# A change to a kernel

A Trainium2 kernel in Tile. Each change is traced through the code before it is run; then its result is given, and at the end why.

## The inputs

From the reference program:

~~~python
D_MODEL = 1024
BATCH = 1
SEQ = 256
DEPTH = 2
D_FF = 2816
DEEPNORM_ALPHA = (2.0 * DEPTH) ** 0.25
DEEPNORM_BETA = (8.0 * DEPTH) ** -0.25
LN_EPS = 1e-5
RMS_EPS = 1e-6
CONV_K = 4
GDN_QK_HEADS = 4
GDN_V_HEADS = 8
GDN_DK = 128
GDN_DV = 128
GDN_CHUNK = 64
GDN_QK_W = GDN_QK_HEADS * GDN_DK
GDN_V_W = GDN_V_HEADS * GDN_DV
GDN_CONV_DIM = 2 * GDN_QK_W + GDN_V_W
SSD_D_INNER = D_MODEL
SSD_HEADDIM = 64
SSD_HEADS = SSD_D_INNER // SSD_HEADDIM
SSD_GROUPS = 2
SSD_STATE = 128
SSD_CHUNK = 128
SSD_CONV_DIM = SSD_D_INNER + 2 * SSD_GROUPS * SSD_STATE
HYB_IN = GDN_CONV_DIM + GDN_V_W + 2 * GDN_V_HEADS + SSD_D_INNER + SSD_CONV_DIM + SSD_HEADS
HYB_OUT = GDN_V_W + SSD_D_INNER
NSA_HEADS = 16
NSA_GROUPS = 2
NSA_DK = 64
NSA_DV = 64
ROPE_DIM = NSA_DK // 4
ROPE_THETA = 500000.0
CMP_LEN = 32
CMP_STRIDE = 16
CMP_HIDDEN = 256
SEL_LEN = 64
SEL_TOPK = 8
SEL_LOCAL = 2
FORCE_SCORE = 1e4
WINDOW = 512
Q_BLOCK = 128
kernel_name = 'hybrid_gdn_ssd_nsa_macaron_deepnorm'
~~~

The reference program's inputs, by name, type and shape:

~~~text
x: float32 [1, 256, 1024]
positions: int32 [1, 256]
ln_g: float32 [2, 3, 1024]
ln_b: float32 [2, 3, 1024]
ffn_w_in: float32 [2, 2, 1024, 5632]
ffn_w_out: float32 [2, 2, 2816, 1024]
hyb_w_in: float32 [1, 1024, 5664]
gdn_conv_w: float32 [1, 4, 2048]
gdn_a_log: float32 [1, 8]
gdn_dt_bias: float32 [1, 8]
gdn_norm_w: float32 [1, 128]
ssd_conv_w: float32 [1, 4, 1536]
ssd_conv_b: float32 [1, 1536]
ssd_a_log: float32 [1, 16]
ssd_dt_bias: float32 [1, 16]
ssd_d: float32 [1, 16]
ssd_norm_w: float32 [1, 1024]
hyb_w_out: float32 [1, 2048, 1024]
nsa_w_in: float32 [1, 1024, 1840]
nsa_cmp_pos: float32 [1, 2, 32, 64]
nsa_cmp_w1: float32 [1, 2, 2048, 256]
nsa_cmp_w2: float32 [1, 2, 256, 64]
nsa_w_out: float32 [1, 1024, 1024]
~~~

## The kernel

This version passes the check below. Parts that the changes do not touch are left out, as marked.

~~~python
import math
from contextlib import ExitStack
import numpy as np
import concourse.bass as bass
import concourse.tile as tile
from concourse import mybir
F32 = mybir.dt.float32
F32R = mybir.dt.float32r
I32 = mybir.dt.int32
AF = mybir.ActivationFunctionType
OP = mybir.AluOpType
AX = mybir.AxisListType.X
AX2 = mybir.AxisListType.XY
PSUM = bass.MemoryType.PSUM
P = 128
T = 256
D = 1024
KD = D // P
DFF = 2816
ALPHA = (2.0 * 2) ** 0.25
LN_EPS = 1e-5
RAW, M4 = 4, 36
# ... lines 23 to 28 stand in the diff
KEPT = ("L", "G")
SHARE = {"tensor": 1.0}
NSA_SB = (("acc",), ("acc", "ps"), ("ps",), ("ps",))
FIRST_BASE, FIRST_STEP, FIRST_X = 36, (2, 2), 1024
CATCH = 1
W_HYB, W_NSA = (60.0, 140.0, 25.0, 40.0, 15.0), (70.0, 60.0, 40.0, 20.0)
KEEP_WARM = 5500
def H3(t, h):
    return t.rearrange("p (h t) -> p h t", h=h)
DEBUG = None
TRACE = None
class Tl:
    def __init__(self, tag, shape, dtype, name, stream, quota, space):
        self.tag, self.shape, self.dtype, self.name = tag, list(shape), dtype, name
        self.stream, self.quota, self.space = stream, quota, space
        self.real = None
        self.acc = []
        self.left = 0
        self.end = 0.0
        self.order = None
        self.slot_free = None
    def view(self):
# ... lines 51 to 53 left out
        return V(self, (), 0, self.shape[0], np.arange(n, dtype=np.int32).reshape(self.shape[1:]), self.dtype)
class V:
    def __init__(self, t, chain, p0, p1, ids, dtype):
        self.t, self.chain, self.p0, self.p1, self.ids, self.dtype = t, chain, p0, p1, ids, dtype
    @property
    def shape(self):
        return [self.p1 - self.p0] + list(self.ids.shape)
    def _new(self, step, ids, p0=None, p1=None, dtype=None):
        return V(self.t, self.chain + (step,), self.p0 if p0 is None else p0, self.p1 if p1 is None else p1, ids,
                 dtype or self.dtype)
    def __getitem__(self, key):
        k = key if isinstance(key, tuple) else (key,)
        a, b, st = k[0].indices(self.p1 - self.p0)
        assert st == 1
        return self._new(("get", key), self.ids[k[1:]], self.p0 + a, self.p0 + b)
    def rearrange(self, pat, **sizes):
        def toks(s):
            out, cur = [], None
            for w in s.replace("(", " ( ").replace(")", " ) ").split():
                if w == "(":
                    cur = []
                elif w == ")":
                    out.append(cur)
                    cur = None
                elif cur is None:
                    out.append([w])
                else:
                    cur.append(w)
            return out
        left, right = (toks(s) for s in pat.split("->"))
        assert left[0] == right[0] and len(left[0]) == 1
        dims = {}
        for grp, n in zip(left[1:], self.ids.shape, strict=True):
            known = 1
            free = None
            for w in grp:
                if w in sizes:
                    dims[w] = sizes[w]
                    known *= sizes[w]
                else:
                    assert free is None
                    free = w
            if free is not None:
                dims[free] = n // known
        names = [w for g in left[1:] for w in g]
        x = self.ids.reshape([dims[w] for w in names])
        x = x.transpose([names.index(w) for g in right[1:] for w in g])
        shape = []
        for g in right[1:]:
            n = 1
            for w in g:
                n *= dims[w]
            shape.append(n)
# ... lines 107 to 112 stand in the diff
        x = self.t.real
        for s in self.chain:
            if s[0] == "get":
                x = x[s[1]]
            elif s[0] == "re":
# ... lines 118 to 123 stand in the diff
class Op:
    __slots__ = ("eng", "fn", "args", "kw", "idx", "prio", "cost", "table", "deps", "succ", "ndep", "ready", "start",
                 "end", "alloc", "dense", "alts", "tiles", "nbytes", "quad", "port")
class Plan:
    SEM = 150.0
    LAT = {"tensor": dict(tensor=0.0, vector=197.0, scalar=197.0, gpsimd=224.0, sync=250.0),
           "vector": dict(tensor=202.0, vector=127.0, scalar=165.0, gpsimd=155.0, sync=120.0),
           "scalar": dict(tensor=217.0, vector=152.0, scalar=131.0, gpsimd=170.0, sync=150.0),
           "gpsimd": dict(tensor=203.0, vector=100.0, scalar=150.0, gpsimd=112.0, sync=150.0)}
    LATE = 84.0
    SWITCH = 1300.0
    def __init__(self):
        self.ops = []
        self.tiles = []
        self.base = 0
# ... lines 139 to 141 left out
    def tile(self, tag, shape, dtype, name, stream="", quota=None, space="SB"):
        t = Tl(tag, shape, dtype, name, stream, quota, space)
        self.tiles.append(t)
        return t.view()
    def add(self, eng, fn, args, kw, alts=None):
        op = Op()
        op.eng, op.fn, op.args, op.kw, op.idx = eng, fn, args, kw, len(self.ops)
        op.prio = op.idx + self.base
# ... lines 150 to 155 left out
        for n, a in enumerate(args):
            if isinstance(a, V):
                (writes if n == 0 else reads).append(a)
        for k, a in kw.items():
            if isinstance(a, V):
                (writes if k == "accum_out" else reads).append(a)
# ... lines 162 to 194 left out
    def price(self, op, eng, fn, args, kw):
        def n(a):
            return a.ids.size
        ps = lambda a: isinstance(a, V) and a.t.space == bass.MemoryType.PSUM
        if eng == "tensor":
# ... lines 200 to 202 left out
            N, M = r.ids.size, l.ids.size
# ... lines 204 to 212 left out
        N = n(args[0]) if isinstance(args[0], V) else n(args[1])
        if isinstance(args[1] if len(args) > 1 else None, V):
            N = max(N, n(args[1]))
# ... lines 216 to 260 left out
    def order(self, caps):
        ops = self.ops
        for op in ops:
# ... lines 264 to 272 left out
            op.dense = op.eng == "tensor" and op.args[1].dtype == F32R and op.args[2].ids.size >= 256
            op.table = self.TABLES.get(getattr(op.args[2], "name", str(op.args[2])) if op.fn == "activation" else "")
        queues = {}
        for t in sorted((t for t in self.tiles if t.order is not None), key=lambda t: t.order):
            queues.setdefault((t.tag, t.stream), []).append(t)
# ... lines 278 to 291 left out
        order = []
        left = len(ops)
        def pending_before(tag, stream, idx):
            for k, q in queues.items():
                if k[0] == tag and k[1] != stream and k[1] not in KEPT and heads[k] < len(q) and q[heads[k]].order < idx:
                    return True
            return False
        def release_ready(op):
            for e in [op.eng] + [a[0] for a in (op.alts or [])]:
                ready[e].append(op)
        def try_alloc(key):
            q = queues[key]
            while heads[key] < len(q):
                t = q[heads[key]]
                wait = blocked[key].get(id(t))
                if not wait:
                    return
                fs = free_slots[t.tag]
                if not fs:
                    return
                if t.quota is not None:
                    small, big = t.quota
                    lim = small if pending_before(t.tag, t.stream, t.order) else big
                    if live[key] >= lim:
                        return
                i = min(range(len(fs)), key=lambda j: fs[j])
                t.slot_free = fs.pop(i)
                live[key] += 1
                heads[key] += 1
                del blocked[key][id(t)]
                granted.append(t)
                for op in wait:
# ... lines 324 to 334 left out
        def deps_done(op):
            for t in list(op.alloc or []):
# ... lines 337 to 339 left out
            if op.alloc:
                for t in op.alloc:
                    blocked[(t.tag, t.stream)].setdefault(id(t), []).append(op)
# ... lines 343 to 349 left out
        while left:
            best = None
            for e in engs:
# ... lines 353 to 358 left out
                for op in lst:
                    r = op.ready
                    pen = self.SWITCH if e == "scalar" and op.table and op.table != table else 0.0
                    st = (r if r > f else f)
# ... lines 363 to 368 left out
                    elif op.port and port > st:
                        st = port
# ... lines 371 to 379 left out
            st = key[0] + pen
# ... lines 381 to 385 left out
            eng, fn, args, kw = alt or (op.eng, op.fn, op.args, op.kw)
# ... lines 387 to 455 left out
        self.plan, self.idx = plan, idx
    def __enter__(self):
        self.plan.gate = self.idx
    def __exit__(self, *a):
        self.plan.gate = None
class K:
# ... lines 462 to 468 left out
    def one(self, shape, name, dtype=F32, bufs=1):
        tag = "c_" + name
        self.caps.setdefault(tag, (bufs, "SB"))
        return self.plan.tile(tag, shape, dtype, name, stream="")
    def sm(self, shape, name, bufs=1, dtype=F32):
        n = 1
        for s in shape[1:]:
            n *= s
        if self.arena is None or self.arena[1] + n > 1024:
            self.arena = [self.m4(1024, "arena"), 0]
        t, o = self.arena
        self.arena[1] += n
        v = t[:shape[0], o:o + n]
        if dtype != F32:
            v = v.bitcast(dtype)
        if len(shape) > 2:
            names = "abcdef"[:len(shape) - 1]
            v = v.rearrange(f"p ({' '.join(names)}) -> p {' '.join(names)}", **dict(zip(names, shape[1:])))
        return v
    def m4(self, n, name, stream="M", dtype=F32):
        quota = QUOTAS[stream]
        return self.plan.tile("m4", [P, 1024], dtype, name, stream=stream, quota=quota)[:, :n]
    def pair(self, name):
        t = self.plan.tile("cv", [P, 2 * T], F32, name)
        return t[:, :T], t[:, T:]
    def bank(self, tag):
        return self.plan.tile(tag, [P, 512], F32, tag, space=bass.MemoryType.PSUM)
    def consts(self):
        nc = self.nc
        self.ones = self.one([P, P], "ones")
        nc.gpsimd.memset(self.ones, 1.0)
        def sel(name, op, cm, cj):
            m = self.one([P, P], name)
            nc.gpsimd.affine_select(m, self.ones, pattern=[[cj, P]], compare_op=op, fill=0.0, base=0,
                                    channel_multiplier=cm)
            return m
        self.zeros = self.one([P, P], "zeros")
        nc.gpsimd.memset(self.zeros, 0.0)
        self.ident = sel("ident", OP.is_equal, 1, -1)
# ... lines 508 to 515 stand in the diff
        self.plan.add("scalar", "activation", (out, in_, AF.Copy), {}, alts=[("vector", "tensor_copy", (out, in_), {})])
    def zero(self, t):
        n = int(t.ids.size) // P
        if len(t.shape) == 3:
            t = t.rearrange("p a b -> p (a b)")
        self.nc.sync.dma_start(H3(t, n), self.zeros[:, None, :].to_broadcast([P, n, P]))
    def split(self, hi, lo, src):
        self.copy(hi, src)
        self.nc.vector.tensor_tensor(lo, src, hi.bitcast(F32), OP.subtract)
    def unit(self, srcs, parts):
        raw = self.plan.tile("raw", [P, 2048], F32, "raw", stream="W")
        for dst, src in srcs:
            self.nc.sync.dma_start(dst(raw), src)
        out = []
        for f in parts:
            v = f(raw)
            n = int(v.ids.size)
            shape = v.shape
            hi = self.m4(n, "whi", "W", F32R)
            lo = self.m4(n, "wlo", "W", F32R)
# ... lines 536 to 538 left out
            out.append((hi, lo))
# ... lines 540 to 556 left out
    def pair_weights(self, w, c0, c1, n):
        out = []
        for k0 in range(0, KD, 4):
            raw = self.plan.tile("raw", [P, 2048], F32, "raw", stream="W")
            step = FIRST_STEP[k0 // 4] if self.first else 4
            self.first = self.first and k0 == 0
            for e in range(0, 4, step):
                for g, c in enumerate((c0, c1)):
                    dst = raw[:, g * 1024 + e * n:g * 1024 + (e + step) * n]
# ... lines 566 to 573 left out
    def mm3(self, out, a, b, start, stop):
        (ah, al), (bh, bl) = a, b
        mm = self.nc.tensor.matmul
        mm(out, ah, bh, start=start, stop=False)
        mm(out, ah, bl, start=False, stop=False)
        mm(out, al, bh, start=False, stop=stop)
# ... lines 580 to 582 left out
    def transpose_half(self, x, b, h, q, scale=None, c0=None):
# ... lines 584 to 601 left out
        ps = self.bank("ps")
# ... lines 603 to 615 left out
    def weave(self, parts):
        done = [0.0] * len(parts)
        live = list(range(len(parts)))
        while live:
            o = len(self.plan.ops)
            waits = []
            for n in sorted(live, key=lambda n: done[n] / parts[n][1]):
                r = next(parts[n][0], self)
                if r is self:
                    live.remove(n)
                if r != 'wait':
                    break
                waits.append(n)
            else:
                raise RuntimeError("every part waits")
            if CATCH:
                for k in waits:
                    done[k] = max(done[k], done[n] / parts[n][1] * parts[k][1])
            done[n] += sum(self.plan.price(op, op.eng, op.fn, op.args, op.kw) * SHARE.get(op.eng, 0.0)
                           for op in self.plan.ops[o:])
        return done
# ... lines 637 to 658 left out
    def layer_norm(self, b, acc, s, gb, x, last):
        nc, V = self.nc, self.nc.vector
        g, bb = gb
        t = self.m4(D, f"h{b}", "L")
        st = self.one([P, 2, 6], "lnst", bufs=2)
# ... lines 664 to 684 left out
    def out_terms(self, acc, terms, first, last, then):
        n = len(terms)
        def go(b, f, c):
            st, w = terms[f]
            cs = slice(c * 512, (c + 1) * 512)
            self.mm3(acc[b][c], st(b), (w[0][:, cs], w[1][:, cs]), first and f == 0, last and f == n - 1)
        cut = max(0, n - self.LAG) if last else n
        for f in range(cut):
            for b in range(2):
                for c in range(2):
                    go(b, f, c)
        for b in range(2):
            for c in range(2):
                for f in range(cut, n):
                    go(b, f, c)
            if then:
                then(b)
    def accs(self):
        return [[self.bank("acc") for c in range(2)] for b in range(2)]
    def ffn(self, l, j, x, then):
# ... lines 705 to 707 left out
        acc = self.accs()
# ... lines 709 to 716 left out
        def out_mm(b, f, g, wo, cols=range(2)):
            for c in cols:
                cs = slice(c * 512, (c + 1) * 512)
# ... lines 720 to 738 left out
        for b in range(2):
            for s in range(NT):
# ... lines 741 to 751 left out
                for e in range(2):
                    if b == 0:
                        gts[2 * s + e] = gtiles(2 * s + e)
                    gh, gl = gts[2 * s + e]
# ... lines 756 to 800 left out
    def row(self, n, name, srcs):
        t = self.sm([P, n], name)
        o = 0
        for s in srcs:
            m = s.shape[-1]
            with self.late():
                self.nc.sync.dma_start(t[:, o:o + m], s.partition_broadcast(P).rearrange("p a d -> p (a d)"))
            o += m
        return t
    def level_masks(self):
        nc = self.nc
        lm = self.sm([P, 2, 32], "lm")
        for lev in (4, 5):
            n = 1 << lev
            nb = 32 // n
            for c in range(2):
                v = lm[c * 64:(c + 1) * 64, lev - 4, :].rearrange("p (j i) -> p j i", i=n)
                o = self.ones[c * 64:(c + 1) * 64, :32].rearrange("p (j i) -> p j i", i=n)
                nc.gpsimd.affine_select(v, o, pattern=[[-2 * n, nb], [0, n]], compare_op=OP.is_ge, fill=0.0,
                                        base=-n, channel_multiplier=1)
                nc.gpsimd.affine_select(v, v, pattern=[[2 * n, nb], [0, n]], compare_op=OP.is_ge, fill=0.0,
                                        base=2 * n - 1, channel_multiplier=-1)
# ... lines 823 to 825 left out
    def conv_tile(self, ps, cw, off, n, c, bias, dst):
# ... lines 827 to 830 left out
        if bias is None:
            nc.scalar.activation(cv, src, AF.Copy, scale=w(3))
        else:
            nc.scalar.activation(cv, src, AF.Identity, scale=w(3), bias=bias)
        for d in (1, 2, 3):
            nc.vector.scalar_tensor_tensor(cv[:, d:], src[:, :T - d], w(3 - d), cv[:, d:], OP.mult, OP.add)
        nc.scalar.activation(dst, cv, AF.Silu)
    def sigmoid(self, dst, src):
        V = self.nc.vector
        V.tensor_scalar(dst, src, -1.0, 87.0, OP.mult, OP.min)
# ... lines 841 to 858 stand in the diff
            for c in range(2):
                ps = self.bank("ps")
                self.proj_tok(x, b, ws[c], ps)
                self.nc.scalar.activation(zs[b][:, c * 512:(c + 1) * 512], ps, AF.Silu)
    def z_gate_steps(self, x, w_in, c0, zs, gated):
        for c in range(2):
            w = self.tok_weights(w_in, c0 + c * 512, 512)
            for b in range(2):
                ps = self.bank("ps")
                for k in range(KD):
                    self.mm3(ps, self.xb(x, b, k), w[k], k == 0, k == KD - 1)
# ... lines 870 to 873 left out
            gated.append(c)
    def hybrid(self, x, then):
        self.arena = None
        nc, i = self.nc, self.i
        V = nc.vector
# ... lines 879 to 881 left out
        two = lambda t: t.rearrange("p (h r) -> p h r", r=2)
# ... lines 883 to 888 left out
        pt = self.bank("mp")
# ... lines 890 to 906 left out
        ps = self.bank("ps")[:32, :T]
        for k in range(KD):
            self.mm3(ps, (wg[0][:, k, :], wg[1][:, k, :]), self.xk(x, k), k == 0, k == KD - 1)
        smT = self.m4(T, "smT")[:32]
        self.copy(smT, ps)
        pt = self.bank("mp")
        for b in range(2):
            nc.tensor.transpose(pt[:, b * 32:(b + 1) * 32], smT[:, b * P:(b + 1) * P], self.ident[:32, :32])
        sm = self.sm([P, 2, 32], "smg")
        self.copy(sm, H3(pt[:, :64], 2))
        nc.scalar.activation(rate, rate, AF.Exp)
# ... lines 918 to 920 left out
        V.tensor_tensor(xs, sm[:, :, 8:32], dtb[:, None, :].to_broadcast([P, 2, 24]), OP.add)
# ... lines 922 to 925 left out
        nc.scalar.activation(t1, t1, AF.Exp, scale=-1.0)
# ... lines 927 to 930 left out
        V.tensor_scalar(sp, t2, 2.0 / 19, 2.0 / 17, OP.mult, OP.add)
        for n in (15, 13, 11, 9, 7, 5, 3, 1):
            V.tensor_tensor(sp, sp, t2, OP.mult)
            V.tensor_scalar(sp, sp, 2.0 / n, None, OP.add)
        V.tensor_tensor(sp, sp, t1, OP.mult)
# ... lines 936 to 952 stand in the diff
            for n in range(0, len(dests), 2):
                w = self.unit_cols(w_in, dests[n][0] * P, 256)
                for e in range(2):
                    c, dst = dests[n + e]
                    ps = self.bank(banks[e])[:, :T]
                    yield from self.proj_steps(x, w[e], ps)
                    self.conv_tile(ps, cw, 0, 16, c, None, dst)
        for _ in gdn_conv([(4 + n, kT[:, n, :]) for n in range(4)] + [(n, qT[:, n, :]) for n in range(4)], ("ps", "acc")):
            pass
        pn = self.bank("mp")[:64, :T]
        for n, src in enumerate((kT, qT)):
            sq = H3(self.m4(1024, "sq"), 4)
            nc.scalar.activation(sq, src, AF.Square)
            for h in range(4):
                o, c = n * 4 + h, h % 2
                nc.tensor.matmul(pn[c * 32:(c + 1) * 32], one_of[:, 31 - o:63 - o], sq[:, h, :],
                                 start=n == 0 and h < 2, stop=n == 1 and h > 1, tile_position=(0, c * 32))
        snT = self.sm([64, T], "snT")
        self.copy(snT, pn)
        pn = self.bank("mp")
# ... lines 973 to 977 left out
        for c in range(2):
            V.tensor_scalar(ss.rearrange("p b n (h two) -> p two b (n h)", two=2)[:, c],
                            H3(pn[:, :128], 2)[:, :, c * 33:c * 33 + 8].rearrange("p b (o two) -> p two b o", two=2)[:, 0],
                            1e-6, None, OP.add)
        nc.gpsimd.tensor_tensor(fl(rn), fl(ss), self.mhalf.to_broadcast([P, 16]), OP.pow)
# ... lines 983 to 988 left out
        bp = self.sm([P, 2, 8], "bp")
        for b in range(2):
            V.tensor_tensor(two(bp[:, b, :]), two(beta[:, b, :]), rk2[:, b, :, None].to_broadcast([P, 4, 2]), OP.mult)
        bcT = xT = snw = None
        oT, blk, vts = [None, None], [], [None, None]
        over, turned, gated = [], [], []
        def delta():
# ... lines 996 to 1002 stand in the diff
                    nc.tensor.matmul(pq[:, h * P:(h + 1) * P], kT[:, h, tb], qT[:, h, tb], start=True, stop=True)
                kq = self.m4(1024, "kq")
                km, qm = H3(kq[:, :512], 4), H3(kq[:, 512:], 4)
                V.tensor_tensor(km, H3(pk, 4), self.m_lt[:, None, :].to_broadcast([P, 4, P]), OP.mult)
# ... lines 1007 to 1016 stand in the diff
            z5 = lambda t: t.rearrange("p (r a b h) -> p r a b h", r=16, a=2, b=2)
            a4 = lambda t: t.rearrange("p (r a c) -> p r a c", r=16, a=2)
            Z, Zt = sw[0][:, :512], sw[0][:, 512:]
            Ab, W, tmp = (sw[1][:, o:o + 256].rearrange("p (r c) -> p r c", c=16) for o in (512, 768, 0))
            self.zero(W)
            nc.gpsimd.affine_select(W, W, pattern=[[1, 16], [-1, 16]], compare_op=OP.not_equal, fill=1.0, base=0,
                                    channel_multiplier=0)
            for b in range(2):
                yield
                for Q in range(4):
                    self.copy(z5(Z)[QS[Q], :, :, b, :].rearrange("p r a h -> p h a r"),
                              blk[b]['AT'][QS[Q], :, QS[Q]].rearrange("p h (a r) -> p h a r", a=2))
# ... lines 1029 to 1031 left out
            for j in range(15):
                u = tmp[:, j + 1:, :j + 1]
                V.tensor_tensor(u, Ab[:, j + 1:, j, None].to_broadcast([P, 15 - j, j + 1]),
                                W[:, j, None, :j + 1].to_broadcast([P, 15 - j, j + 1]), OP.mult)
                V.tensor_tensor(W[:, j + 1:, :j + 1], W[:, j + 1:, :j + 1], u, OP.subtract)
                yield
            for e in range(2):
                V.tensor_scalar(a4(Z)[:, :, e, :], W, hm[:, e:e + 1], None, OP.mult)
            V.transpose(Zt, Z)
            for b, d in enumerate(blk):
                Y = H3(self.m4(1024, f"Y{b}"), 8)
                self.zero(Y)
                XT = self.m4(1024, f"XT{b}")
                X, Tt = H3(XT[:, :512], 8), H3(XT[:, 512:], 8)
                self.zero(XT[:, 512:])
                for Q in range(4):
                    self.copy(Y[QS[Q], :, QS[Q]].rearrange("p h (a r) -> p h a r", a=2),
                              z5(Zt)[QS[Q], :, :, b, :].rearrange("p r a h -> p h a r"))
                for q in range(2):
# ... lines 1051 to 1054 left out
                    for c in range(2):
                        cp = slice(c * 64, c * 64 + 64)
# ... lines 1057 to 1059 left out
            for lev in (4, 5):
# ... lines 1061 to 1064 left out
                for b, d in enumerate(blk):
                    AT, X, Y, Tt = d['AT'], d['X'], d['Y'], d['T']
# ... lines 1067 to 1092 left out
            for b, d in enumerate(blk):
                AT, X, Y, Tt = d['AT'], d['X'], d['Y'], d['T']
# ... lines 1095 to 1111 left out
            S = None
            neg = self.sm([P, 8], "neg")
            V.tensor_scalar(neg, eg[:, 1, 0:8], -1.0, None, OP.mult)
            for b, d in enumerate(blk):
                tb = slice(b * P, (b + 1) * P)
                while vts[b] is None:
                    yield 'wait'
# ... lines 1119 to 1138 left out
                if b == 0:
                    S = H3(self.m4(1024, "S"), 8)
# ... lines 1141 to 1188 left out
        def space():
# ... lines 1190 to 1205 left out
            with self.late():
                nc.sync.dma_start(snw, i['ssd_norm_w'].partition_broadcast(P).rearrange("p a d -> p (a d)"))
            bcT = H3(self.m4(1024, "bcT", "S"), 4)
            xT = [H3(self.m4(1024, f"xT{n}", "S"), 4) for n in range(2)]
            dests = [(8 + n, bcT[:, n, :]) for n in (0, 2, 1, 3)] + [(n, xT[n // 4][:, n % 4, :]) for n in range(8)]
            for n in range(0, 12, 2):
                ws = [self.unit_cols(w_in, 4112 + dests[n][0] * P, 256)] if n > 2 else []
                for e in range(2):
                    c, dst = dests[n + e]
                    w = ws[0][e] if ws else self.unit_cols(w_in, 4112 + c * P, P)[0]
                    ps = self.bank("ps")[:, :T]
                    yield from self.proj_steps(x, w, ps)
                    self.conv_tile(ps, cw, 64, 12, c, cw[:, 112 + c:113 + c], dst)
                if n in (6, 10):
                    over.append(n)
        def gate():
            yield from self.z_gate_steps(x, w_in, 3088, zs, gated)
        def space2():
# ... lines 1224 to 1226 left out
            for q in range(2):
                while len(over) <= q:
                    yield 'wait'
                cols = slice(q * 512, (q + 1) * 512)
                hs = slice(8 + q * 8, 16 + q * 8)
                xds, ys = (self.m4(1024, f"{n}{q}", "S").rearrange("p (b c) -> p b c", b=2) for n in ("xdt", "y"))
                S0 = None
                for b in range(2):
                    tb = slice(b * P, (b + 1) * P)
                    xdt, y = xds[:, b], ys[:, b]
                    yield
                    pt = self.bank("mp")
                    for c in range(4):
                        nc.tensor.transpose(pt[:, c * P:(c + 1) * P], xT[q][:, c, tb], self.ident)
                    V.tensor_tensor(hv(xdt), hv(pt), sp[:, b, hs, None].to_broadcast([P, 8, 64]), OP.mult)
                    V.tensor_tensor(hv(y), hv(pt), dsk[:, q * 8:q * 8 + 8, None].to_broadcast([P, 8, 64]), OP.mult)
                    pc = self.bank("mp")
                    nc.tensor.matmul(pc[:, :P], bcT[:, q, tb], bcT[:, 2 + q, tb], start=True, stop=True)
                    cb = self.sm([P, P], "cb", bufs=2)
# ... lines 1246 to 1253 stand in the diff
                        nc.tensor.matmul(ps[:, h * 64:(h + 1) * 64], G[:, h, :], xdt[:, h * 64:h * 64 + 64], start=True, stop=True)
                    V.tensor_tensor(y, y, ps, OP.add)
                    if b == 1:
                        yield
                        po = self.bank("mp")
                        nc.tensor.matmul(po, bcT[:, 2 + q, tb], S0, start=True, stop=True)
                        t = self.m4(512, "yo", "S")
                        V.tensor_tensor(hv(t), hv(po), eg[:, 1, hs, None].to_broadcast([P, 8, 64]), OP.mult)
                        V.tensor_tensor(y, y, t, OP.add)
                    else:
                        V.tensor_tensor(hv(xdt), hv(xdt), ek[:, 0, hs, None].to_broadcast([P, 8, 64]), OP.mult)
                        S0 = self.m4(512, "S0", "S")
                        yield
                        pt = self.bank("mp")
                        nc.tensor.transpose(pt[:, :P], bcT[:, q, tb], self.ident)
                        bt = self.sm([P, P], "bt")
                        self.copy(bt, pt[:, :P])
                        yield
                        ps = self.bank("mp")
                        nc.tensor.matmul(ps, bt, xdt, start=True, stop=True)
                        self.copy(S0, ps)
                    while len(gated) <= q:
                        yield 'wait'
                    V.tensor_tensor(y, y, zs[b][:, cols], OP.mult)
                    sg = self.sm([P, 3], "sg2", bufs=2)
                    sq = self.m4(512, "ysq", "S")
# ... lines 1280 to 1283 left out
                while len(over) < 2:
                    yield 'wait'
# ... lines 1286 to 1288 left out
        acc = []
        def out_a():
            while len(turned) < 2:
                yield 'wait'
            acc.extend(self.accs())
            for s in range(4):
                wo = self.unit_rows(w_out, 2 * s, 2, 0, D)
                for e in range(2):
                    for b in range(2):
                        for c in range(2):
                            cs = slice(c * 512, (c + 1) * 512)
# ... lines 1300 to 1303 left out
        terms = []
# ... lines 1305 to 1308 left out
    def rope_tables(self):
        nc, V = self.nc, self.nc.vector
# ... lines 1311 to 1328 left out
        M = 1.5 * 2.0 ** 23
        self.cs = []
# ... lines 1331 to 1359 left out
    def nsa(self, x, then):
        self.arena = None
        nc, i = self.nc, self.i
        V = nc.vector
# ... lines 1364 to 1401 left out
        nc.gpsimd.affine_select(mz, mz, pattern=[[0, 4], [-1, P]], compare_op=OP.is_ge, fill=-BIG, base=0,
                                channel_multiplier=1)
# ... lines 1404 to 1408 left out
        for b in range(2):
            nc.gpsimd.affine_select(cm[:, 0, b, :], self.ones[:, :15], pattern=[[-16, 15]], compare_op=OP.is_ge,
                                    fill=0.0, base=b * P - 31, channel_multiplier=1)
        V.tensor_scalar(cm[:, 1], cm[:, 0], BIG, -BIG, OP.mult, OP.add)
        def blk(name, w):
            m = self.sm([P, P // w], name)
            nc.gpsimd.affine_select(m, self.ones[:, :P // w], pattern=[[-w, P // w]], compare_op=OP.is_ge, fill=0.0,
                                    base=0, channel_multiplier=1)
            nc.gpsimd.affine_select(m, m, pattern=[[w, P // w]], compare_op=OP.is_ge, fill=0.0,
                                    base=w - 1, channel_multiplier=-1)
# ... lines 1419 to 1463 left out
        def wait(*what):
            while not done.issuperset(what):
                yield 'wait'
        def dense():
            for b in range(2):
                yield from kv(b)
                if b == 1:
                    yield from compress_in()
                yield from queries(0, wq, [b])
                keys(b)
                self.sigmoid(gat[:, b], gat[:, b])
                done.add(("k", b))
                self.scale_h(b)
                yield
            yield from queries(1, self.tok_weights(w_in, 512, 512), range(2))
# ... lines 1479 to 1481 left out
        X = self.m4(1024, "X").rearrange("p (v k g c) -> p v k g c", v=2, k=16, g=2)
        def compress_in():
            wc = self.unit_cols(w_in, 1024, 256)
            nc.gpsimd.memset(X[:, :, :, :, 15:16], 0.0)
            for v in range(2):
                ps = self.bank("ps")[:, :T]
                yield from self.proj_steps(x, wc[v], ps)
                for g in range(2):
                    src = ps[g * 64:(g + 1) * 64]
                    self.copy(F[0:64, v, g, :], src)
                    self.copy(F[64:128, v, g, 0:255], src[:, 1:256])
                for a in range(2):
                    f = F[:, v, :, 16 * a:16 * a + 240].rearrange("p g (c k two) -> p k g c two", k=8, two=2)[:, :, :, :, 0]
                    V.tensor_tensor(X[:, v, a * 8:(a + 1) * 8, :, :15], f,
                                    pos[:, v, a * 8:(a + 1) * 8, None, None].to_broadcast([P, 8, 2, 15]), OP.add)
            done.add("X")
        def compress():
            yield from wait("X")
            for v in range(2):
                ph = self.bank("mp")[:, :256]
                w1 = i['nsa_cmp_w1'][0, v].rearrange("(k p) n -> p k n", p=P)
                for h in range(2):
                    raw = self.plan.tile("raw", [P, 2048], F32, "raw", stream="W")
                    r3 = H3(raw, 8)
                    nc.sync.dma_start(r3, w1[:, h * 8:h * 8 + 8, :])
                    for k in range(8):
                        c = k % 4
                        nc.tensor.matmul(ph[c * 32:(c + 1) * 32], X[:, v, h * 8 + k].rearrange("p g c -> p (g c)"),
                                         r3[:, k, :], start=h == 0 and k < 4, stop=h == 1 and k >= 4,
                                         tile_position=(0, c * 32))
                        if c == 3:
                            yield
                part = self.sm([P, 256], "part", bufs=2)
                self.copy(part, ph)
                yield
                pm = self.bank("mp")
                for a in range(2):
                    nc.tensor.matmul(pm[:, a * 32:(a + 1) * 32], part[:, a * P:(a + 1) * P], i4, start=True, stop=True)
                hid = self.sm([P, 2, 2, 16], "hid", bufs=2)
                nc.scalar.activation(hid.rearrange("p a g c -> p (a g c)"), pm[:, :64], AF.Silu)
                if v == 0:
                    yield
                    pk = self.bank("mp")
# ... lines 1525 to 1527 left out
                    V.tensor_tensor(kcb, H3(pk[:, :32], 2)[:, :, None, :].to_broadcast([P, 2, 2, 16]),
                                    b64[:, None, :, None].to_broadcast([P, 2, 2, 16]), OP.mult)
                else:
                    hr = self.m4(512, "hr").rearrange("p (a g n c) -> p a g n c", a=2, g=2, n=8)
                    V.tensor_copy(hr.rearrange("p a g n c -> p (a g) n c"),
                                  hid.rearrange("p a g c -> p (a g) c")[:, :, None, :].to_broadcast([P, 4, 8, 16]))
                    yield
                    pv = self.bank("mp")
# ... lines 1536 to 1539 left out
                    V.tensor_tensor(vbd, H3(pv[:, :128], 2)[:, :, None, :].to_broadcast([P, 2, 8, 64]),
                                    b16[:, None, :, None].to_broadcast([P, 2, 8, 64]), OP.mult)
        def cmp_probs(b):
            gv = gat[:, b, :].rearrange("p (h r) -> p h r", r=3)
            pc = self.bank("mp")
# ... lines 1545 to 1550 left out
            V.tensor_tensor(ev, H3(pc[:, :256], 16)[:, :, :15], cm[:, 1, b, None, :].to_broadcast([P, 16, 15]), OP.add)
            mx = self.sm([P, 3, 16], "mxc", bufs=2)
            V.tensor_reduce(mx[:, 0], ev, AX, OP.max)
            V.tensor_tensor(ev, ev, mx[:, 0, :, None].to_broadcast([P, 16, 15]), OP.subtract)
            nc.scalar.activation(ev, ev, AF.Exp)
# ... lines 1556 to 1571 left out
        SB, turn = NSA_SB, [0]
        def attend(g, b):
            N = (b + 1) * P
# ... lines 1575 to 1577 left out
            for half in range(2):
# ... lines 1579 to 1599 left out
                        tiles.append(self.m4(1024, "P", "P").rearrange("p (h r t) -> p h r t", r=2, t=N))
# ... lines 1601 to 1613 left out
                for r in range(2):
                    tq = None
                    for kb in range(b + 1):
# ... lines 1617 to 1620 left out
                        if b == 0:
                            if r == 0:
                                tl = self.m4(1024, "PT", "Q")
                            dst = tl[:, r * 512:(r + 1) * 512]
                        else:
                            if kb == 0:
                                tl = self.m4(1024, "PT", "Q")
                            dst = tl[:, kb * 512:(kb + 1) * 512]
                        self.copy(dst, pt)
                        PT[half, r, kb] = dst
            po = self.bank(("acc", "mp")[g])
# ... lines 1632 to 1639 left out
            yield from wait(("c", b))
# ... lines 1641 to 1646 left out
        def attention():
            for g in range(2):
                for b in range(2):
                    yield from wait(("k", b), ("q", g, b))
                    yield from attend(g, b)
                    done.add(("o", g, b))
        def compressed():
            yield from compress()
            for b in range(2):
                yield from wait(("q", 0, b), ("q", 1, b))
                yield from cmp_probs(b)
        w_out = i['nsa_w_out'][0].rearrange("(k p) n -> p k n", p=P)
        acc = []
        def term(t):
            parts = self.unit_rows(w_out, 2 * t, 2, 0, D)
            return [((lambda b, k=2 * t + e: self.xb(oT, b, k)), parts[e]) for e in range(2)]
        def out_g0():
            yield from wait(("o", 0, 0), ("o", 0, 1))
            acc.extend(self.accs())
            for t in range(2):
                for n, (st, w) in enumerate(term(t)):
                    for b in range(2):
                        for c in range(2):
                            cs = slice(c * 512, (c + 1) * 512)
                            self.mm3(acc[b][c], st(b), (w[0][:, cs], w[1][:, cs]), t + n == 0, False)
                            yield
        self.weave(list(zip((attention(), dense(), compressed(), out_g0()), W_NSA)))
        self.out_terms(acc, term(2) + term(3), False, True, lambda b: then(b, acc))
    def run(self, stages):
        nc = self.nc
        self.ah = [None, None]
        self.first = True
        x = self.new_x()
        warm = self.bank("acc")
        def spin(*heads):
            for n in heads:
                nc.tensor.matmul(warm[:, :n * P], self.ones, self.ones[:, None, :].to_broadcast([P, n, P]),
                                 start=True, stop=True)
        spin(4, 2)
        for b in range(2):
            self.plan.base = FIRST_BASE * b
            h = self.m4(D, f"h{b}", "L")
            for cs in [slice(0, 512), slice(512, D)] if b == 0 else [slice(c, c + FIRST_X) for c in range(0, D, FIRST_X)]:
                nc.sync.dma_start(h[:, cs], self.i['x'][0, b * P:(b + 1) * P, cs])
            for q in range(2):
                self.transpose_half(x, b, h, q)
                if b == 0:
                    with _Gate(self.plan, len(self.plan.ops) - 3):
                        spin(2 + 2 * q)
            self.ah[b] = h
        self.plan.base = 0
        for n, (kind, l, j, idx) in enumerate(stages):
            last = n == len(stages) - 1
            state = {}
            def then(b, acc, s, state=state, last=last, l=l, idx=idx):
                if b == 0:
                    state['x'] = None if last else self.new_x()
                    state['gb'] = self.ln_params(l, idx)
                self.layer_norm(b, acc, s, state['gb'], state['x'], last)
            if kind == 'ffn':
                self.ffn(l, j, x, lambda b, acc: then(b, acc, 0.5))
            elif kind == 'hyb':
                self.hybrid(x, lambda b, acc: then(b, acc, 1.0))
            else:
                self.nsa(x, lambda b, acc: then(b, acc, 1.0))
            x = state['x']
STAGES = [('ffn', 0, 0, 0), ('hyb', 0, 0, 1), ('ffn', 0, 1, 2), ('ffn', 1, 0, 0), ('nsa', 1, 0, 1), ('ffn', 1, 1, 2)]
def program(tc, ctx, ins, stages):
    caps = dict(CAPS)
    plan = Plan()
    K(plan, ins, caps).run(stages)
# ... lines 1718 to 1724 stand in the diff
_INS = ['x', 'positions', 'ln_g', 'ln_b', 'ffn_w_in', 'ffn_w_out', 'hyb_w_in', 'gdn_conv_w', 'gdn_a_log',
        'gdn_dt_bias', 'gdn_norm_w', 'ssd_conv_w', 'ssd_conv_b', 'ssd_a_log', 'ssd_dt_bias', 'ssd_d',
        'ssd_norm_w', 'hyb_w_out', 'nsa_w_in', 'nsa_cmp_pos', 'nsa_cmp_w1', 'nsa_cmp_w2', 'nsa_w_out']
def kernel(**inputs):
    import concourse.bacc as bacc
    from concourse.bass_utils import run_bass_kernel_spmd
    nc = bacc.Bacc("TRN2", target_bir_lowering=False, num_devices=1, dynamic_dma_scratch_size=4096)
    arrays, ins = {}, {}
    for name in _INS:
        a = np.ascontiguousarray(inputs[name])
        if a.dtype.kind in "iu":
            a = a.astype(np.int64)
        arrays[f"in_{name}_dram"] = a
        ins[name] = nc.dram_tensor(f"in_{name}_dram", a.shape, mybir.dt.from_np(a.dtype), kind="ExternalInput").ap()
# ... lines 1739 to 1743 left out
~~~

## The check

Each version is built for the chip and then run in the instruction-level simulator with its race detector on. The run must end, and the outputs must be finite and agree with the reference within bounds. A version can fail by a data race, a semaphore race, a deadlock, NaN or inf, wrong values, a read of memory that it has not written, or a refusal by the build. The simulator fills memory that was never written with NaN and refuses most reads of bytes that still belong to an earlier tile. Tile gives a tile its slot at its first write; tiles of one tag take their slots in the order in which the code first writes them, while other ready work may be reordered; a deadlock over slots is found when the kernel is built.

## Change 1, to the kernel above

~~~diff
--- before.py
+++ after.py
@@ -23,6 +23,7 @@
 CAPS = {
     "raw": (RAW, "SB"), "m4": (M4, "SB"), "x": (2, "SB"),
     "cv": (3, "SB"),
+    "dr": (1, bass.MemoryType.DRAM),
     "ps": (2, bass.MemoryType.PSUM), "mp": (2, bass.MemoryType.PSUM), "acc": (4, bass.MemoryType.PSUM),
 }
 QUOTAS = {"M": None, "S": (8, 8), "Z": (4, 4), "L": (4, 4), "G": (4, 4), "P": (5, 5), "Q": (5, 5), "W": (12, 24)}
@@ -107,6 +108,10 @@
         return self._new(("re", pat, sizes), x.reshape(shape))
     def to_broadcast(self, shape):
         return self._new(("bc", list(shape)), np.broadcast_to(self.ids, shape[1:]))
+    def spread(self, n):
+        v = self._new(("all", n), self.ids)
+        v.n = n
+        return v
     def bitcast(self, dt):
         return self._new(("bit", dt), self.ids, dtype=dt)
     def real(self):
@@ -118,6 +123,8 @@
                 x = x.rearrange(s[1], **s[2])
             elif s[0] == "bc":
                 x = x.to_broadcast(s[1])
+            elif s[0] == "all":
+                x = x.partition_broadcast(s[1]).rearrange("p a b -> p (a b)")
             else:
                 x = x.bitcast(s[1])
         return x
@@ -508,8 +515,6 @@
         self.m_le = sel("m_le", OP.is_ge, -1, 1)
         self.m_lt = sel("m_lt", OP.is_gt, -1, 1)
         self.m_gt = sel("m_gt", OP.is_gt, 1, -1)
-        self.m_gtr = self.one([P, P], "m_gtr", F32R)
-        self.copy(self.m_gtr, self.m_gt)
         self.mhalf = self.one([P, 1], "mhalf")
         nc.vector.memset(self.mhalf, -0.5)
     def copy(self, out, in_):
@@ -841,18 +846,11 @@
         self.nc.scalar.activation(dst, dst, AF.Exp)
         V.tensor_scalar(dst, dst, 1.0, None, OP.add)
         V.reciprocal(dst, dst)
-    def decays(self, g, dst, stream, bank):
+    def decays(self, cum, r0, cs, dst):
         nc = self.nc
-        for q in range(2):
-            bm = self.m4(1024, "bm", stream, F32R).rearrange("p (e h t) -> p e h t", e=2, h=4)
-            for e in range(2):
-                nc.gpsimd.affine_select(bm[:, e], g[e][:, q * 4:q * 4 + 4, None].to_broadcast([P, 4, P]),
-                                        pattern=[[0, 4], [1, P]], compare_op=OP.is_ge, fill=0.0, base=0,
-                                        channel_multiplier=-1)
-            ps = self.bank(bank)
-            for e in range(2):
-                nc.tensor.matmul(ps, self.m_gtr, bm[:, e].rearrange("p h t -> p (h t)"), start=e == 0, stop=e == 1)
-            nc.scalar.activation(dst[:, q * 4:q * 4 + 4, :], H3(ps, 4), AF.Exp)
+        nc.sync.dma_start(dst.rearrange("p h t -> p (h t)"), cum[r0:r0 + 8, :].spread(P))
+        for h in range(8):
+            nc.scalar.activation(dst[:, h, :], dst[:, h, :], AF.Exp, bias=cs[:, h:h + 1])
     def z_gate(self, x, w_in, c0, zs):
         ws = [self.tok_weights(w_in, c0 + c * 512, 512) for c in range(2)]
         for b in range(2):
@@ -936,17 +934,20 @@
         V.scalar_tensor_tensor(sp, xs, 0.0, sp, OP.max, OP.add)
         g = self.sm([P, 2, 24], "g24")
         V.scalar_tensor_tensor(g, sp, -1.0, rate[:, None, :].to_broadcast([P, 2, 24]), OP.mult, OP.mult)
-        gh, gl = (self.sm([P, 2, 24], n, dtype=F32R) for n in ("gh", "gl"))
-        V.tensor_copy(gh, g)
-        V.tensor_tensor(gl, g, gh.bitcast(F32), OP.subtract)
-        g2 = [gh, gl]
         pg = self.bank("mp")
         gf = g.rearrange("p b h -> p (b h)")
         for n, m in enumerate((self.m_le, self.m_gt, self.ones)):
             nc.tensor.matmul(pg[:, n * 48:(n + 1) * 48], m, gf, start=True, stop=True)
+        nc.tensor.matmul(pg[:48, 384:512], gf, self.m_le, start=True, stop=True)
         E = self.sm([P, 3, 2, 24], "E")
         nc.scalar.activation(E.rearrange("p a b h -> p (a b h)"), pg[:, :144], AF.Exp)
         eg, ek = E[:, 0], E[:, 1]
+        cs = self.sm([P, 2, 24], "cs")
+        V.tensor_scalar(cs.rearrange("p b h -> p (b h)"), pg[:, :48], -1.0, None, OP.mult)
+        cT = self.sm([48, P], "cT")
+        V.tensor_copy(cT, pg[:48, 384:512])
+        cum = self.plan.tile("dr", [48, P], F32, "cum", space=bass.MemoryType.DRAM)
+        nc.sync.dma_start(cum, cT)
         kT = H3(self.m4(1024, "kT"), 4)
         qT = H3(self.m4(1024, "qT"), 4)
         def gdn_conv(dests, banks=("ps", "ps")):
@@ -996,7 +997,7 @@
             for b in range(2):
                 tb = slice(b * P, (b + 1) * P)
                 DT = H3(self.m4(1024, f"DT{b}"), 8)
-                self.decays([t[:, b, 0:8] for t in g2], DT, "M", "acc")
+                self.decays(cum, b * 24, cs[:, b, 0:8], DT)
                 pk, pq = self.bank("acc"), self.bank("acc")
                 for h in range(4):
                     nc.tensor.matmul(pk[:, h * P:(h + 1) * P], kT[:, h, tb], kT[:, h, tb], start=True, stop=True)
@@ -1007,10 +1008,12 @@
                 V.tensor_tensor(qm, H3(pq, 4), self.m_le[:, None, :].to_broadcast([P, 4, P]), OP.mult)
                 AT = H3(self.m4(1024, f"AT{b}"), 8)
                 yield
-                for h in range(8):
-                    V.scalar_tensor_tensor(AT[:, h, :], DT[:, h, :], bp[:, b, h:h + 1], km[:, h // 2, :], OP.mult, OP.mult)
+                V.tensor_tensor(AT.rearrange("p (h r) t -> p h r t", r=2), km[:, :, None, :].to_broadcast([P, 4, 2, P]),
+                                two(bp[:, b, :])[:, :, :, None].to_broadcast([P, 4, 2, P]), OP.mult)
+                V.scalar_tensor_tensor(AT, DT, 1.0, AT, OP.min, OP.mult)
                 d4 = DT.rearrange("p (h r) t -> p h r t", r=2)
-                V.tensor_tensor(d4, d4, qm[:, :, None, :].to_broadcast([P, 4, 2, P]), OP.mult)
+                for r in range(2):
+                    V.scalar_tensor_tensor(d4[:, :, r, :], d4[:, :, r, :], 1.0, qm, OP.min, OP.mult)
                 blk.append(dict(attnT=DT, AT=AT))
             QS = [slice(32 * Q, 32 * Q + 32) for Q in range(4)]
             sw = [self.m4(1024, f"sw{n}") for n in range(2)]
@@ -1246,8 +1249,8 @@
                     V.tensor_tensor(cb, pc[:, :P], self.m_le, OP.mult)
                     G = H3(self.m4(1024, "G", "S"), 8)
                     yield
-                    self.decays([t[:, b, 8 + q * 8:16 + q * 8] for t in g2], G, "S", "mp")
-                    V.tensor_tensor(G, G, cb[:, None, :].to_broadcast([P, 8, P]), OP.mult)
+                    self.decays(cum, b * 24 + 8 + q * 8, cs[:, b, hs], G)
+                    V.scalar_tensor_tensor(G, G, 1.0, cb[:, None, :].to_broadcast([P, 8, P]), OP.min, OP.mult)
                     yield
                     ps = self.bank("mp")
                     for h in range(8):
@@ -1718,7 +1721,7 @@
     order = plan.order({k: n for k, (n, _) in caps.items()})
     pools = {}
     for tag, (n, space) in caps.items():
-        kw = dict(space=PSUM) if space == bass.MemoryType.PSUM else {}
+        kw = dict(space=dict(PSUM=PSUM, DRAM=bass.MemoryType.DRAM)[space]) if space != "SB" else {}
         pools[tag] = (ctx.enter_context(tc.tile_pool(name="t_" + tag, bufs=n, **kw)), n)
     plan.emit(tc, pools, order)
     return plan
~~~

### Trace

1. The hunks, in order.
 - `CAPS` gains tag `dr`, one slot, in DRAM.
 - `V.spread` adds a chain step `"all"`, and `real` turns it into `partition_broadcast(n)` plus a rearrange.
 - `m_gtr` and its copy go.
 - `decays` drops its `bm` tiles, PSUM bank and matmuls. It becomes one broadcast DMA from `cum` and eight Exp activations in place.
 - In `hybrid`, `gh`, `gl` and `g2` go. A fourth matmul into `pg[:48, 384:512]` arrives, with `cs` [P,2,24], `cT` [48,P], the DRAM tile `cum` [48,P] and a store.
 - In `delta`, the `decays` call changes, and `AT` and `d4` are formed with `OP.min` 1.0.
 - In `space2`, the same is done for `G`.
 - `program` chooses a pool space through a dictionary.

2. `CAPS` and the pool. Only one `cum` tile is made, since the stage list has one `hyb` entry. One slot in `dr` therefore never has to be reused, and no instruction waits for a second slot. The line `dict(PSUM=PSUM, DRAM=bass.MemoryType.DRAM)[space]` indexes string keys with a `MemoryType` value. Is that a key error? It works if the member compares and hashes as its name; the definition is not printed, so this stays a small open risk. A pool with space DRAM is itself a supported kind.

3. `spread`. `cum` has ids of shape [128] and partitions 0 to 48. `cum[r0:r0+8, :]` keeps p0 and p1 as r0 and r0+8, and `spread` leaves both unchanged, so overlap tracking sees the 8 rows that are really read. `V` has no `__slots__`, so `v.n = n` is legal. The real view is [128,8,128], flattened to [128,1024]; rows of 128 are contiguous, so a and b merge. The destination `"p h t -> p (h t)"` is also [128,1024]. The sizes match, and the partition step of 0 is on a source, where the Trainium skill (DMA: Bandwidth & Descriptors) allows repeats.

4. Row indices. `gf` is `"p b h -> p (b h)"`, so column b*24+h. Calls use r0 = 0 and 24 for GDN, and b*24+8+q*8 = 8, 16, 32, 40 for SSD. The last ends at 48, the height of `cum`. The bias slices are `cs[:, b, 0:8]` and `cs[:, b, hs]` with hs = 8:16 or 16:24. Both sides name the same heads.

5. The fourth matmul. The stationary operand `gf` is [128,48] and the moving operand `m_le` [128,128], so the output is [48,128], which fits `pg[:48, 384:512]` within one 512-column bank. `m_le` keeps t - s >= 0, so row j holds the sum over s <= t of g. The first matmul with the operands exchanged gives `pg[t, j]`, the same sum. Does its `start=True` spoil the three earlier groups? The Trainium skill (PSUM) says the flag clears bits and leaves data, and each earlier group is a single finished matmul at columns 0:144. Nothing accumulates afterwards, so they stand.

6. Readers of `pg`. ScalarE reads 0:144, and VectorE reads 0:48 and [:48, 384:512]. Could ScalarE and VectorE collide on the bank? Tile serializes pairs of engines on one bank of a tensor. Every byte read is written: 384:512 only on partitions 0 to 47, and only those are copied into `cT`.

7. DRAM round trip. `nc.sync.dma_start(cum, cT)` writes all 48 rows; later loads read 8 rows each. Issue order on a queue gives no landing order, so a semaphore is needed. `cum` is a pool tile, and the loads are read-after-write accesses on it, so Tile orders them. `cT` is written by `tensor_copy` before the store, also tracked.

8. `decays` in values. Partition s, head h, column t receives cum[h,t], then `Exp` with bias -cum[s,h]. For t >= s the exponent is the sum of g over s+1..t, which is what `m_gt` and the masked `bm` gave. For t < s the exponent is positive: minus the sum of g over t+1..s. Does it overflow? g is -softplus times exp(a_log); with up to 127 terms the exponent may pass 88, and the activation then writes +inf into an intermediate tile. The input values are not printed.

9. Follow such an inf. `V.scalar_tensor_tensor(AT, DT, 1.0, AT, OP.min, OP.mult)` takes min(inf,1) = 1 before the product, and `AT` is already km*bp with km zero for t <= s. The result is 0, not inf*0. `d4` has `OP.min` before `qm`, and `G` before `cb`, both zero below the diagonal through `m_le`. No NaN forms, and valid entries are at most 1 apart from rounding, so the clamp leaves them. Whether a transient inf alone is rejected is not shown by the printed lines; the outputs remain finite.

10. Shapes in `delta`. `AT` as [P,4,2,128], `km` broadcast likewise, and `two(bp[:, b, :])[:, :, :, None]` broadcast to the same. Each has three free dimensions, within the ISA's 4-D operand form. `d4[:, :, r, :]` is [P,4,128], as is `qm`; r = 0 and 1 cover all eight heads. Head h uses `km` index h//2, as before. In-place outputs match their input element for element.

11. Precision. Differences of fp32 cumulative sums of a few hundred lose roughly 1e-5, and the relative error of Exp is of that order. The old path carried hi and lo parts, so this is somewhat coarser, yet tiny after decay.

12. Slots. Arena use changes from 96 columns (`gh`, `gl`) to 176, so at most one more `m4` tile, while two `bm` tiles per call and a bank per half disappear. The quota of 8 for `S` sees less load. No printed reader of `m_gtr` remains. The waits in the weave (`over`, `gated`, `vts`, `turned`) are untouched.

13. Weighing. The riskiest new access is the broadcast load from `cum`, closed by its being one tracked DRAM tile written whole beforehand. The remaining possible faults are a transient inf from the unclamped Exp, neutralized by `OP.min`, and the dictionary lookup in `program`. Neither follows with certainty, so a pass is forecast.

Verdict before the run: it passes the check (chance of passing: 70 in 100).

### Result

The version produced NaN or inf.

~~~text
NonfiniteError: dt.float32@DT1_388_2490_set+640:[[1024, 128], [1, 128]]_acted has 319 nonfinite elements, 1.947021484375%
~~~

## Trying a fix

Step 8 found the overflow, and step 9 left open whether an intermediate inf is rejected: it is. `DT1` at +640 with 128 columns is head 5, `cum` row 29, and 319 of 16384 values are nonfinite. The exponent itself must be capped, inside `decays`, which serves `G` too.

~~~diff
--- before.py
+++ after.py
@@ -851,5 +851,6 @@
         nc.sync.dma_start(dst.rearrange("p h t -> p (h t)"), cum[r0:r0 + 8, :].spread(P))
         for h in range(8):
-            nc.scalar.activation(dst[:, h, :], dst[:, h, :], AF.Exp, bias=cs[:, h:h + 1])
+            nc.vector.tensor_scalar(dst[:, h, :], dst[:, h, :], cs[:, h:h + 1], 0.0, OP.add, OP.min)
+        nc.scalar.activation(dst, dst, AF.Exp)
     def z_gate(self, x, w_in, c0, zs):
         ws = [self.tok_weights(w_in, c0 + c * 512, 512) for c in range(2)]
~~~

Every exponent is now at most 0 before `Exp`, so each result lies between 0 and about 1, for `DT` and `G` alike. Entries with t >= s keep their value apart from rounding, and the masks still zero the rest. No tile or slot is added. What remains is the mixed scalar pair in `tensor_scalar`, the coarser difference of cumulative sums against the output bounds, and any later fault that the early stop hid. Chance of passing: 83 in 100.

The patched version passed the check.

The pass confirms that capping the exponent at 0 removes the inf reported in `DT1`, and that no write of `DT` or `G` is nonfinite any more; whether `G` ever held an inf is not shown, and the patched version was not run on a chip. It cures the fault and keeps the `cum` broadcast. It gives up the bias fused into `Exp`: eight `tensor_scalar` calls on VectorE precede one activation. The later `OP.min` clamps on `AT`, `d4` and `G` are now needless and could go. No other printed `Exp` takes such an unmasked difference.

## Why change 1 failed

The deciding rule is the check's own: it lists "NaN or inf" as a failure, and the message shows it applied to the write of an intermediate tile.

Before the change, `decays` masked `g` with `affine_select` and summed with `m_gtr`, so the positions t < s held exp(0) = 1.

By the failing code, `OP.min` with 1.0 turns +inf into 1 before a masked zero multiplies it. So on a chip likely no harm follows and only the checker objects (not run).

The trace in hindsight. Step 9 is right in its values but left the deciding question open, though step 8 had the overflow. The check names "NaN or inf" among the failures beside its demand for finite outputs, so the inf should have weighed against a pass. Later clamping does not undo a nonfinite write.

The change itself was a sign: adding `OP.min` 1.0 to `AT`, `d4` and `G` makes sense only if entries well above 1 are expected from the Exp. Step 13 errs with "neutralized by `OP.min`" and ranks the broadcast load as the riskiest access.

The other open risk, the dictionary lookup in step 2, did no harm: the failing run got as far as this activation, and the patched version passed with that line unchanged. The index, shape and arena counts of steps 4, 5, 10 and 12 hold on recount. The coarser sums of step 11 stayed within the bounds in the patched version.

To carry over. When a change replaces a sum masked before an Exp by an unmasked difference clamped afterwards, work out the sign and size of the exponent in the discarded half. This check rejects an inf at an activation's write, before any later `OP.min`.
